# A change to a kernel

A Trainium2 kernel in Tile. Each change is traced through the code before it is run; then its result is given, and at the end why.

## The inputs

From the reference program:

~~~python
D_MODEL = 1024
BATCH = 1
SEQ = 1024
DEPTH = 2
DEC_BATCH = 1
DEC_SEQ = 256
PAST_LEN = 128
GRID_W = 64
HEAD_DIM = 64
N_Q_HEADS = 8
N_KV_HEADS = 2
Q_PER_KV = N_Q_HEADS // N_KV_HEADS
Q_WIDTH = N_Q_HEADS * HEAD_DIM
KV_WIDTH = N_KV_HEADS * HEAD_DIM
SG_GROUPS = 8
SG_GROUP_DIM = 64
SG_WIDTH = SG_GROUPS * SG_GROUP_DIM
CHUNK = 128
Q_BLOCK = 128
D_FF = 2048
CONV_W = 3
ROPE_THETA = 10000.0
EPS = 1e-6
IN_WIDTH = Q_WIDTH + 2 * KV_WIDTH + 2 * SG_WIDTH + 2 * D_MODEL
kernel_name = "hybrid_gqa_gmlp_convffn_encoder"
_drawn_inputs = setup_inputs
def setup_inputs(seed: int = 0) -> dict:
    key = jax.random.key(seed)
    ks = jax.random.split(key, 20)
    f32 = jnp.float32
    def nrm(k, shape, fan_in):
        return jax.random.normal(k, shape, f32) * (fan_in ** -0.5)
    def gain(k, shape):
        return 1.0 + 0.02 * jax.random.normal(k, shape, f32)
    return {
        "x_prompt": jax.random.normal(ks[0], (BATCH, SEQ, D_MODEL), f32),
        "x_sample": jax.random.normal(ks[1], (DEC_BATCH, DEC_SEQ, D_MODEL), f32),
        "attn_norm_g": gain(ks[2], (DEPTH, D_MODEL)),
        "w_in": nrm(ks[3], (DEPTH, D_MODEL, IN_WIDTH), D_MODEL),
        "q_norm_g": gain(ks[4], (DEPTH, HEAD_DIM)),
        "k_norm_g": gain(ks[5], (DEPTH, HEAD_DIM)),
        "sg_norm_g": gain(ks[6], (DEPTH, SG_WIDTH)),
        "sg_w": nrm(ks[7], (DEPTH, SG_GROUPS, CHUNK, CHUNK), CHUNK),
        "sg_b": gain(ks[8], (DEPTH, SG_GROUPS, CHUNK)),
        "w_branch_a": nrm(ks[9], (DEPTH, Q_WIDTH, D_MODEL), Q_WIDTH),
        "w_branch_b": nrm(ks[10], (DEPTH, SG_WIDTH, D_MODEL), SG_WIDTH),
        "w_mix_out": nrm(ks[11], (DEPTH, D_MODEL, D_MODEL), D_MODEL),
        "ffn_norm_g": gain(ks[12], (DEPTH, D_MODEL)),
        "w_up": nrm(ks[13], (DEPTH, D_MODEL, 2 * D_FF), D_MODEL),
        "conv_w": nrm(ks[14], (DEPTH, CONV_W, 2 * D_FF), CONV_W),
        "conv_b": 0.02 * jax.random.normal(ks[15], (DEPTH, 2 * D_FF), f32),
        "w_down": nrm(ks[16], (DEPTH, D_FF, D_MODEL), D_FF),
        "final_norm_g": gain(ks[17], (D_MODEL,)),
    }
def setup_inputs(seed=0):
    import zlib
    import numpy as np
    out = dict(_drawn_inputs(seed))
    spreads = {}
    factors = {'attn_norm_g': 2.934,
     'q_norm_g': 8.0,
     'k_norm_g': 8.0,
     'sg_norm_g': 5.447,
     'sg_b': 5.84,
     'ffn_norm_g': 2.788,
     'conv_b': 2.707,
     'final_norm_g': 2.871}
    for name, (base, spread) in spreads.items():
        noise = np.random.default_rng([zlib.crc32(name.encode()), seed]).standard_normal(out[name].shape)
        drawn = base * np.exp(spread * noise) if base else spread * noise
        out[name] = __import__('jax').numpy.asarray(drawn.astype(out[name].dtype))
    for name, factor in factors.items():
        out[name] = (out[name] * factor).astype(out[name].dtype)
    return out
~~~

## The kernel

This version passes the check below. Parts that the changes do not touch are left out, as marked.

~~~python
import math
from contextlib import ExitStack
import numpy as np
import concourse.bass as bass
import concourse.tile as tile
from concourse import mybir
from concourse._compat import with_exitstack
from concourse.masks import make_identity
F32 = mybir.dt.float32
F32R = mybir.dt.float32r
AF = mybir.ActivationFunctionType
ALU = mybir.AluOpType
AX = mybir.AxisListType
P = 128
D = 1024
S_P, S_S = 1024, 256
NT = S_P + S_S
DEPTH = 2
DFF = 2048
HD = 64
NH = 8
GRID_W = 64
EPS = 1e-6
GO = (0, 512, 1024)
GN = (512, 512, 256)
NTILE = NT // P
TILES_PER_LAYER = 94
CQ, CK, CV, CU, CVS, CGA, CGB = 0, 512, 640, 768, 1280, 1792, 2816
C_ATT, C_FFN, C_FIN, C_SG, C_CW, C_CB = 0, 16, 32, 40, 48, 48 + 192
NCV = 48 + 192 + 64
class FM:
    def __init__(self, alloc, nk, dt, name):
        self.nk, self.dt, self.name, self.alloc = nk, dt, name, alloc
        self.slots = [None, None, None]
    def per(self, g):
        return min(self.nk, 2 if g < 2 else 4)
    def make(self, g):
        if self.slots[g] is None:
            per = self.per(g)
            self.slots[g] = [
                self.alloc([P, per, GN[g]], self.dt, f"{self.name}_{g}_{i}")
                for i in range(self.nk // per)
            ]
        return self
    def slot(self, g, i):
        return self.slots[g][i]
    def ch(self, g, k):
        per = self.per(g)
        return self.slots[g][k // per][:, k % per, :]
    def tok(self, t, k):
# ... lines 51 to 56 stand in the diff
    ctx.enter_context(tc.manual_schedule())
# ... lines 58 to 72 stand in the diff
    nc.vector.memset(ones, 1.0)
    nhalf = cpool.tile([P, 16], F32, name="nhalf")
    nc.vector.memset(nhalf, -0.5)
    cv = cpool.tile([P, NCV], F32, name="cv")
    nc.sync.dma_start(out=cv, in_=cvec)
    class Weights:
        def __init__(self):
            self.nst = 0
            self.nsp = 0
            self.st = {}
            self.hl = {}
        def fetch(self, upto):
            while self.nst < min(upto, DEPTH * TILES_PER_LAYER):
                t = stpool.tile([P, 1024], F32, name=f"st{self.nst}", tag="st")
# ... lines 87 to 89 left out
        def ensure(self, upto):
            while self.nsp < min(upto, DEPTH * TILES_PER_LAYER):
                i = self.nsp
                self.fetch(i + 1)
                st = self.st.pop(i)
                hi = wpool.tile([P, 1024], F32R, name=f"wh{i}", tag="w")
                lo = wpool.tile([P, 1024], F32R, name=f"wl{i}", tag="w")
                nc.scalar.copy(out=hi, in_=st)
                nc.gpsimd.tensor_tensor(out=lo, in0=st, in1=hi.bitcast(F32), op=ALU.subtract)
                self.hl[i] = (hi, lo)
                self.nsp += 1
                self.fetch(i + 4)
        def __getitem__(self, i):
            return self.hl[i]
    W = Weights()
    def wk(i, j, n):
        hi, lo = W[i]
        return hi[:, j * n : (j + 1) * n], lo[:, j * n : (j + 1) * n]
    def mm3(out, whi, wlo, mhi, mlo, start, stop):
        nc.tensor.matmul(out=out, lhsT=whi, rhs=mhi, start=start, stop=False)
        nc.tensor.matmul(out=out, lhsT=whi, rhs=mlo, start=False, stop=False)
        nc.tensor.matmul(out=out, lhsT=wlo, rhs=mhi, start=False, stop=stop)
    def split_hi(out, in_):
        nc.scalar.copy(out=out, in_=in_)
    def split_lo(out, in_, hi, eng):
        eng.tensor_tensor(out=out, in0=in_, in1=hi.bitcast(F32), op=ALU.subtract)
    def rsqrt_small(dst, src, n):
        nc.gpsimd.tensor_tensor(out=dst, in0=src, in1=nhalf[:, :n], op=ALU.pow)
    deferred = []
    def pop_deferred():
        if deferred:
            deferred.pop(0)()
# ... lines 122 to 253 stand in the diff
            xs_dram = xT
# ... lines 255 to 268 stand in the diff
        sgb_t = mpool.tile([P, 4, P], F32, name="sgb_t", tag="m")
        nc.sync.dma_start(out=sgb_t, in_=sgb[l])
        W.ensure(wb0 + 4)
        vsn = []
# ... lines 273 to 288 stand in the diff
            v = smpool.tile([P, 1], F32, name="vv", tag="vv")
            nc.vector.tensor_scalar(
                out=v, in0=ss, scalar1=1.0 / 512, scalar2=EPS, op0=ALU.mult, op1=ALU.add
            )
            r = smpool.tile([P, 1], F32, name="vr", tag="vr")
            rsqrt_small(r, v, 1)
            nc.vector.tensor_scalar_mul(dst, dst, r)
        ushi, uslo = FM(salloc, 4, F32R, "ush"), FM(salloc, 4, F32R, "usl")
# ... lines 297 to 314 stand in the diff
                        rhs=sgw_t[:, c * 256 : (c + 1) * 256], start=True, stop=True,
                    )
# ... lines 317 to 325 left out
            nc.vector.tensor_tensor(out=gu, in0=gu, in1=gate, op=ALU.mult)
            for g in range(3):
                hi = ushi.ch(g, c)
# ... lines 329 to 362 stand in the diff
        rA, rB = [], []
        for i in range(2):
            r = mpool.tile([P, 2, 8, HD], F32, name=f"rope{i}", tag="m")
# ... lines 366 to 368 left out
            if i == 0:
                nc.vector.tensor_scalar_mul(r, r, 1.0 / math.sqrt(HD))
            nc.vector.tensor_tensor(
                out=r, in0=r, in1=gq.unsqueeze(2).to_broadcast([P, 2, 8, HD]), op=ALU.mult
# ... lines 373 to 383 stand in the diff
                out=ss[:, :nh], in_=sq.rearrange("p (h d) -> p h d", d=HD), axis=AX.X, op=ALU.add
            )
            nc.vector.tensor_scalar(
                out=ss[:, :nh], in0=ss[:, :nh], scalar1=1.0 / HD, scalar2=EPS, op0=ALU.mult, op1=ALU.add
# ... lines 388 to 396 left out
            for b in range(2):
                nc.vector.tensor_tensor(
                    out=o4[:, :, :, b], in0=s4[:, :, :, 1 - b],
                    in1=b4[:, :, b].unsqueeze(1).to_broadcast([P, nh, 2, 16]), op=ALU.mult,
# ... lines 401 to 408 stand in the diff
        kvi = wb0 + 28
        kP = [[salloc([P, 1024], F32R, f"kP{h}{j}") for j in range(2)] for h in range(2)]
        kS = salloc([P, 2, 2, 256], F32R, "kS")
        vT = [salloc([P, 4, 2, P], F32R, f"vT{j}") for j in range(3)]
        def kview(h, j, t):
            if t < 8:
# ... lines 415 to 429 stand in the diff
                nc.gpsimd.tensor_tensor(
                    out=kk[:, :, 1, j], in0=kr, in1=kk[:, :, 0, 0].bitcast(F32), op=ALU.subtract
# ... lines 432 to 438 stand in the diff
                        pst[:, (2 * h + j) * P : (2 * h + j + 1) * P],
                        kk[:, h, j].rearrange("p a d -> p (a d)").bitcast(F32), ident,
# ... lines 441 to 447 left out
            else:
                nc.scalar.copy(
# ... lines 450 to 509 stand in the diff
                self.nk = 1024 if t < 8 else 256
                self.p, self.m, self.s = [None, None], [None, None], [None, None]
                self.ps = [None, None]
# ... lines 513 to 519 stand in the diff
                        kk = kP[self.kv][j][:, o : o + w] if self.t < 8 else kS[:, self.kv, j]
                        nc.tensor.matmul(
                            out=ps[:, o : o + w], lhsT=qT[self.t][:, h], rhs=kk,
# ... lines 523 to 529 left out
            def expo(self, a):
                p = salloc([P, 1024], F32, "p")
                s = smpool.tile([P, 1], F32, name="sm", tag="sm")
                nc.scalar.activation(
                    out=p[:, : self.nk], in_=self.ps[a][:, : self.nk], func=AF.Exp, bias=self.m[a],
                    scale=1.0, accum_out=s,
                )
                self.p[a], self.s[a] = p, s
            def scale(self, a):
# ... lines 539 to 544 left out
            def transposes(self, a):
                nb = self.nk // P
                if self.pT is None:
                    self.pT = []
                    for b in range(0, nb, 4):
                        n = min(4, nb)
                        self.pT.append(
                            [salloc([P, n, 256], F32R, "pTh"), salloc([P, n, 256], F32R, "pTl")]
# ... lines 553 to 559 stand in the diff
                        )
                    hi = self.pT[b // 4][0][:, :, a * P : (a + 1) * P]
                    lo = self.pT[b // 4][1][:, :, a * P : (a + 1) * P]
                    nc.scalar.copy(out=hi, in_=ps[:, :n])
                    nc.vector.tensor_tensor(
                        out=lo, in0=ps[:, :n], in1=hi.bitcast(F32), op=ALU.subtract
                    )
            def pv(self):
# ... lines 568 to 574 stand in the diff
                    lhsT = vT[kt // 4][:, kt % 4, self.kv]
                    for j in range(2):
# ... lines 577 to 588 left out
                hi = ohi.tok(self.t, self.hp)
# ... lines 590 to 593 left out
        units = [Unit(t, hp) for t in torder for hp in range(4)]
        for a in range(2):
# ... lines 596 to 601 stand in the diff
                if nx is not None:
                    nx.scores(a)
                u.transposes(a)
                if nx is not None:
                    nx.expo(a)
                    nx.scale(a)
# ... lines 608 to 622 stand in the diff
            b = talloc([P, NT], F32, "tb_s")
# ... lines 624 to 755 stand in the diff
                up_g(j, ps, True)
                round_mid(acts.pop(j // 2 - 1), wi, x)
# ... lines 758 to 777 stand in the diff
    def cols(w, c0, n, ks):
        return w[ks, :, c0 : c0 + n].transpose(1, 0, 2).reshape(P, -1)
# ... lines 780 to 785 left out
    def branch(w, c):
        w4 = w.reshape(4, P, D)
        return np.concatenate([cols(w4, (c + j) * P, P, slice(0, 4)) for j in range(2)], axis=1)
# ... lines 789 to 796 left out
    for i in range(4):
        out.append(cols(w_in, CQ, 512, slice(2 * i, 2 * i + 2)))
    def rnd(w, r):
        wr = w.reshape(-1, P, D)[2 * r : 2 * r + 2]
# ... lines 801 to 810 stand in the diff
        if j >= 2 and j % 2 == 0:
            out.extend(rnd(wd, j // 2 - 1))
        out.append(kblock(wu, (16 + j) * P))
# ... lines 814 to 860 left out
def kernel(**inputs):
# ... lines 862 to 868 left out
    arrays, args = {}, []
    for name in _INS:
        arr = lay[name]
        arrays[f"in_{name}_dram"] = arr
        args.append(
            nc.dram_tensor(f"in_{name}_dram", arr.shape, mybir.dt.from_np(arr.dtype), kind="ExternalInput").ap()
# ... lines 875 to 884 left out
~~~

## The check

Each version is built for the chip and then run in the instruction-level simulator with its race detector on. The run must end, and the outputs must be finite and agree with the reference within bounds. A version can fail by a data race, a semaphore race, a deadlock, NaN or inf, wrong values, a read of memory that it has not written, or a refusal by the build. The simulator fills memory that was never written with NaN and refuses most reads of bytes that still belong to an earlier tile. Tile gives a tile its slot at its first write; tiles of one tag take their slots in the order in which the code first writes them, while other ready work may be reordered; a deadlock over slots is found when the kernel is built.

## Change 1, to the kernel above

~~~diff
--- before.py
+++ after.py
@@ -51,6 +51,13 @@
         g = min(t // 4, 2)
         o = t * P - GO[g]
         return self.ch(g, k)[:, o : o + P]
+class FMR:
+    def __init__(self, hi, lo):
+        self.h, self.l, self.n = hi, lo, 2 * len(hi)
+    def hi(self, k):
+        return self.h[k // 2][:, k % 2]
+    def lo(self, k):
+        return self.l[k // 2][:, k % 2]
 @with_exitstack
 def encoder_trunk(ctx, tc, xT, wts, sgw, sgb, cvec, qkg, rope, yT):
     nc = tc.nc
@@ -58,15 +65,21 @@
     cpool = ctx.enter_context(tc.tile_pool(name="cpool", bufs=1))
     wpool = ctx.enter_context(tc.tile_pool(name="wpool", bufs=8))
     stpool = ctx.enter_context(tc.tile_pool(name="stpool", bufs=3))
-    spool = ctx.enter_context(tc.tile_pool(name="spool", bufs=36))
+    spool = ctx.enter_context(tc.tile_pool(name="spool", bufs=35))
     tpool = ctx.enter_context(tc.tile_pool(name="tpool", bufs=4))
     mpool = ctx.enter_context(tc.tile_pool(name="mpool", bufs=2))
     smpool = ctx.enter_context(tc.tile_pool(name="smpool", bufs=8))
     dpool = ctx.enter_context(tc.tile_pool(name="dpool", bufs=1, space=bass.MemoryType.DRAM))
+    p2 = ctx.enter_context(tc.tile_pool(name="p2", bufs=2, space=bass.MemoryType.PSUM))
+    p1 = ctx.enter_context(tc.tile_pool(name="p1", bufs=4, space=bass.MemoryType.PSUM))
     def salloc(shape, dt, name):
         return spool.tile(shape, dt, name=name, tag="s")
     def talloc(shape, dt, name):
         return tpool.tile(shape, dt, name=name, tag="t")
+    def two():
+        return p2.tile([P, S_P], F32, name="two", tag="two")
+    def one():
+        return p1.tile([P, 512], F32, name="one", tag="one")
     ident = cpool.tile([P, P], F32, name="ident")
     make_identity(nc, ident)
     ones = cpool.tile([P, P], F32, name="ones")
@@ -122,132 +135,142 @@
     def flush_deferred():
         while deferred:
             deferred.pop(0)()
+    rstd_b = cpool.tile([P, NT], F32, name="rstd_b")
+    rstd_t = cpool.tile([P, 16], F32, name="rstd_t")
     class Norm:
-        def __init__(self, x, g, gcol, hhi, hlo, one, final=False):
-            self.x, self.g, self.gcol = x, g, gcol
-            self.hhi, self.hlo, self.one, self.final = hhi, hlo, one, final
-            self.n = GN[g]
-            self.nt = self.n // P
-            self.acc = None
-            self.tail = None
-        def square(self, i):
-            n = self.n
+        def __init__(self, x, gcol, hhi, hlo):
+            self.x, self.gcol, self.hhi, self.hlo = x, gcol, hhi, hlo
+            self.acc = {}
+        def pair(self, g, i):
+            n = GN[g]
+            if self.hhi is not None:
+                self.hhi.make(g)
+                self.hlo.make(g)
+                for k in (2 * i, 2 * i + 1):
+                    xs, hi = self.x.ch(g, k), self.hhi.ch(g, k)
+                    gk = cv[:, self.gcol + k : self.gcol + k + 1]
+                    nc.scalar.activation(out=hi, in_=xs, func=AF.Identity, scale=gk)
+                    nc.vector.scalar_tensor_tensor(
+                        out=self.hlo.ch(g, k), in0=xs, scalar=gk, in1=hi.bitcast(F32),
+                        op0=ALU.mult, op1=ALU.subtract,
+                    )
             sq = talloc([P, 2, n], F32, f"sq{i}")
-            if self.g < 2:
-                src = self.x.slot(self.g, i)
+            if g < 2:
+                src = self.x.slot(g, i)
             else:
                 src = self.x.slot(2, i // 2)[:, 2 * (i % 2) : 2 * (i % 2) + 2, :]
             nc.scalar.activation(out=sq, in_=src, func=AF.Square)
             if i == 0:
-                self.acc = sq
-            elif i < 3:
-                nc.gpsimd.tensor_tensor(out=self.acc, in0=self.acc, in1=sq, op=ALU.add)
+                self.acc[g] = sq
             else:
-                self.tail = sq
-        def stat(self):
-            ps = self.one.tile([P, 512], F32, name="ps_stat", tag="one")
-            for t in range(self.nt):
-                o = t * P
-                parts = [self.acc[:, 0], self.acc[:, 1], self.tail[:, 0], self.tail[:, 1]]
-                for j, a in enumerate(parts):
-                    nc.tensor.matmul(
-                        out=ps[:, t : t + 1], lhsT=a[:, o : o + P], rhs=ones[:, 0:1],
-                        start=(j == 0), stop=(j == 3),
-                    )
+                acc = self.acc[g]
+                nc.gpsimd.tensor_tensor(out=acc, in0=acc, in1=sq, op=ALU.add)
+                if i == 3:
+                    nc.gpsimd.tensor_tensor(out=acc[:, 0], in0=acc[:, 0], in1=acc[:, 1], op=ALU.add)
+        def stat(self, g):
+            nt = GN[g] // P
+            acc = self.acc.pop(g)
+            ps = one()
+            for t in range(nt):
+                nc.tensor.matmul(
+                    out=ps[:, t : t + 1], lhsT=acc[:, 0, t * P : (t + 1) * P], rhs=ones[:, 0:1],
+                    start=True, stop=True,
+                )
             v = smpool.tile([P, 4], F32, name="nv", tag="nv")
-            r = smpool.tile([P, 4], F32, name="nr", tag="nr")
-            nt = self.nt
             nc.vector.tensor_scalar(
                 out=v[:, :nt], in0=ps[:, :nt], scalar1=1.0 / D, scalar2=EPS,
                 op0=ALU.mult, op1=ALU.add,
             )
-            rsqrt_small(r[:, :nt], v[:, :nt], nt)
+            r = rstd_t[:, 4 * g : 4 * g + nt]
+            rsqrt_small(r, v[:, :nt], nt)
             self.diag = talloc([P, 4, P], F32, "diag")
             nc.vector.tensor_tensor(
                 out=self.diag[:, :nt], in0=ident.unsqueeze(1).to_broadcast([P, nt, P]),
-                in1=r[:, :nt].unsqueeze(2).to_broadcast([P, nt, P]), op=ALU.mult,
-            )
-        def apply(self):
-            n = self.n
-            pb = self.one.tile([P, 512], F32, name="ps_b", tag="one")
+                in1=r.unsqueeze(2).to_broadcast([P, nt, P]), op=ALU.mult,
+            )
+        def bcast(self, g):
+            n = GN[g]
+            ps = one()[:, :n]
             nc.tensor.matmul(
-                out=pb[:, :n], lhsT=ones, rhs=self.diag[:, : self.nt].rearrange("p a b -> p (a b)"),
+                out=ps, lhsT=ones, rhs=self.diag[:, : n // P].rearrange("p a b -> p (a b)"),
                 start=True, stop=True,
             )
-            per = 2 if self.g < 2 else 4
-            self.hhi.make(self.g)
-            if not self.final:
-                self.hlo.make(self.g)
+            nc.scalar.copy(out=rstd_b[:, GO[g] : GO[g] + n], in_=ps)
+        def finish(self, g, y):
+            per = self.x.per(g)
+            n = GN[g]
             for i in range(8 // per):
-                xs = self.x.slot(self.g, i)
-                ht = self.hhi.slot(self.g, i) if self.final else talloc([P, per, n], F32, "ht")
+                xs = self.x.slot(g, i)
                 for j in range(per):
                     k = i * per + j
                     nc.vector.scalar_tensor_tensor(
-                        out=ht[:, j], in0=xs[:, j], scalar=cv[:, self.gcol + k : self.gcol + k + 1],
-                        in1=pb[:, :n], op0=ALU.mult, op1=ALU.mult,
+                        out=xs[:, j], in0=xs[:, j], scalar=cv[:, self.gcol + k : self.gcol + k + 1],
+                        in1=rstd_b[:, GO[g] : GO[g] + n], op0=ALU.mult, op1=ALU.mult,
                     )
-                if self.final:
-                    o = i * per * P
-                    nc.sync.dma_start(
-                        out=yT[o : o + per * P, GO[self.g] : GO[self.g] + n].rearrange(
-                            "(c p) n -> p c n", p=P
-                        ),
-                        in_=ht,
-                    )
-                else:
-                    hi = self.hhi.slot(self.g, i)
-                    split_hi(hi, ht)
-                    split_lo(self.hlo.slot(self.g, i), ht, hi, nc.vector if i % 2 else nc.gpsimd)
-    def psum(name):
-        st = ExitStack()
-        big = st.enter_context(tc.tile_pool(name=name + "big", bufs=2, space=bass.MemoryType.PSUM))
-        one = st.enter_context(tc.tile_pool(name=name + "one", bufs=2, space=bass.MemoryType.PSUM))
-        return st, big, one
-    def bigtile(pool):
-        return pool.tile([P, 1536], F32, name="big", tag="big")
-    def onetile(pool):
-        return pool.tile([P, 512], F32, name="one", tag="one")
-    def feature_chunk(ps, wb, ahi, alo, nk, groups=(0, 1, 2)):
-        for g in groups:
-            out = ps[:, GO[g] : GO[g] + GN[g]]
-            for k in range(nk):
-                whi, wlo = wb(k)
-                mm3(out, whi, wlo, ahi.ch(g, k), alo.ch(g, k), k == 0, k == nk - 1)
-    def load_x(src, x):
+                o = i * per * P
+                nc.sync.dma_start(
+                    out=y[o : o + per * P, GO[g] : GO[g] + n].rearrange("(c p) n -> p c n", p=P),
+                    in_=xs,
+                )
+    def feature_group(ps, g, wb, ahi, alo, nk):
+        out = ps[0][:, GO[g] : GO[g] + GN[g]] if g < 2 else ps[1][:, : GN[2]]
+        for k in range(nk):
+            whi, wlo = wb(k)
+            mm3(out, whi, wlo, ahi.ch(g, k), alo.ch(g, k), k == 0, k == nk - 1)
+    def feature_chunk(wb, ahi, alo, nk):
+        ps = (two(), one())
         for g in range(3):
-            x.make(g)
-            per = 2 if g < 2 else 4
-            for i in range(8 // per):
-                nc.sync.dma_start(
-                    out=x.slot(g, i),
-                    in_=src[i * per * P : (i + 1) * per * P, GO[g] : GO[g] + GN[g]].rearrange(
-                        "(c p) n -> p c n", p=P
-                    ),
-                )
+            feature_group(ps, g, wb, ahi, alo, nk)
+        return ps
+    def times(out, ps, in1):
+        return [
+            lambda: nc.vector.tensor_tensor(out=out[:, :S_P], in0=ps[0], in1=in1[:, :S_P], op=ALU.mult),
+            lambda: nc.vector.tensor_tensor(
+                out=out[:, S_P:], in0=ps[1][:, :S_S], in1=in1[:, S_P:], op=ALU.mult
+            ),
+        ]
+    def run(fs):
+        for f in fs:
+            f()
+    def token_rows(ps, t, wi, per, n):
+        for k in range(8):
+            whi, wlo = wk(wi + k // per, k % per, n)
+            nc.tensor.matmul(out=ps, lhsT=hhi.tok(t, k), rhs=whi, start=(k == 0), stop=False)
+            nc.tensor.matmul(out=ps, lhsT=hhi.tok(t, k), rhs=wlo, start=False, stop=False)
+            nc.tensor.matmul(out=ps, lhsT=hlo.tok(t, k), rhs=whi, start=False, stop=(k == 7))
+            yield k
+    def move_x(src, dst, xx, g, load):
+        per = xx.per(g)
+        for i in range(8 // per):
+            d = (src if load else dst)[i * per * P : (i + 1) * per * P, GO[g] : GO[g] + GN[g]].rearrange(
+                "(c p) n -> p c n", p=P
+            )
+            if load:
+                nc.sync.dma_start(out=xx.slot(g, i), in_=d)
+            else:
+                nc.sync.dma_start(out=d, in_=xx.slot(g, i))
     x = FM(salloc, 8, F32, "x0")
-    st, big, one = psum("p0")
+    hhi, hlo = FM(salloc, 8, F32R, "hh0"), FM(salloc, 8, F32R, "hl0")
+    norm = Norm(x, C_ATT, hhi, hlo)
     for g in range(3):
         x.make(g)
-        per = 2 if g < 2 else 4
-        for i in range(8 // per):
-            nc.sync.dma_start(
-                out=x.slot(g, i),
-                in_=xT[i * per * P : (i + 1) * per * P, GO[g] : GO[g] + GN[g]].rearrange(
-                    "(c p) n -> p c n", p=P
-                ),
-            )
+        move_x(xT, None, x, g, True)
         if g == 0:
             W.fetch(3)
-    hhi, hlo = FM(salloc, 8, F32R, "hh0"), FM(salloc, 8, F32R, "hl0")
-    for g in range(3):
-        nm = Norm(x, g, C_ATT, hhi, hlo, one)
-        for i in range(4):
-            nm.square(i)
-        nm.stat()
-        nm.apply()
-        if g == 0:
-            W.ensure(4)
+    for i in range(4):
+        norm.pair(0, i)
+        W.ensure(i + 1)
+    todo = {}
+    for i in range(4):
+        todo[(0, i)] = [lambda i=i: norm.pair(1, i)]
+    todo[(0, 0)].append(lambda: norm.stat(0))
+    todo[(1, 0)] = [lambda: norm.bcast(0)]
+    for i in range(4):
+        todo[(2, i)] = [lambda i=i: norm.pair(2, i)]
+    todo[(1, 3)] = [lambda: norm.stat(1)]
+    todo[(2, 0)].append(lambda: norm.bcast(1))
+    todo[(4, 0)] = [lambda: norm.stat(2)]
+    todo[(5, 0)] = [lambda: norm.bcast(2)]
     for l in range(DEPTH):
         wb0 = l * TILES_PER_LAYER
         if l == 0:
@@ -255,14 +278,7 @@
         else:
             xs_dram = dpool.tile([D, NT], F32, name="xspill")
             for g in range(3):
-                per = 2 if g < 2 else 4
-                for i in range(8 // per):
-                    nc.sync.dma_start(
-                        out=xs_dram[i * per * P : (i + 1) * per * P, GO[g] : GO[g] + GN[g]].rearrange(
-                            "(c p) n -> p c n", p=P
-                        ),
-                        in_=x.slot(g, i),
-                    )
+                move_x(None, xs_dram, x, g, False)
         x = None
         sgw_t = mpool.tile([P, 1024], F32, name="sgw_t", tag="m")
         nc.sync.dma_start(out=sgw_t, in_=sgw[l])
@@ -273,16 +289,16 @@
         for t in range(NTILE):
             if t % 2 == 0:
                 vsn.append(salloc([P, 2, 512], F32, f"vsn{t}"))
-            ps = onetile(one)
-            for k in range(8):
-                whi, wlo = wk(wb0 + k // 2, k % 2, 512)
-                nc.tensor.matmul(out=ps, lhsT=hhi.tok(t, k), rhs=whi, start=(k == 0), stop=False)
-                nc.tensor.matmul(out=ps, lhsT=hhi.tok(t, k), rhs=wlo, start=False, stop=False)
-                nc.tensor.matmul(out=ps, lhsT=hlo.tok(t, k), rhs=whi, start=False, stop=(k == 7))
-                if t == NTILE - 1 and k % 2 == 1:
-                    W.ensure(wb0 + 4 + k // 2 + 1)
+            ps = one()
+            for k in token_rows(ps, t, wb0, 2, 512):
+                if k % 2 == 1:
+                    run(todo.pop((t, k // 2), []))
+                    if t == NTILE - 1:
+                        W.ensure(wb0 + 4 + k // 2 + 1)
             dst = vsn[t // 2][:, t % 2]
-            nc.scalar.activation(out=dst, in_=ps, func=AF.Gelu_apprx_tanh)
+            nc.scalar.activation(
+                out=dst, in_=ps, func=AF.Gelu_apprx_tanh, scale=rstd_t[:, t : t + 1]
+            )
             sq = talloc([P, 512], F32, "vsq")
             ss = smpool.tile([P, 1], F32, name="vss", tag="vss")
             nc.scalar.activation(out=sq, in_=dst, func=AF.Square, accum_out=ss)
@@ -297,18 +313,11 @@
         for g in range(3):
             ushi.make(g)
             uslo.make(g)
-        for c in range(4):
-            wi = wb0 + 4 + c
-            ps = bigtile(big)
-            feature_chunk(ps, lambda k: wk(wi, k, P), hhi, hlo, 8)
-            W.ensure(wi + 4)
-            gu = talloc([P, NT], F32, "gu")
-            nc.scalar.activation(out=gu, in_=ps[:, :NT], func=AF.Gelu_apprx_tanh)
+        def spatial(c, gu):
             gate = talloc([P, NT], F32, "gate")
             for tp in range(NTILE // 2):
-                pso = onetile(one)
+                pso = one()
                 for j in range(2):
-                    t = 2 * tp + j
                     nc.tensor.matmul(
                         out=pso[:, j * 256 : (j + 1) * 256],
                         lhsT=vsn[tp][:, j, c * P : (c + 1) * P],
@@ -329,34 +338,40 @@
                 src = gu[:, GO[g] : GO[g] + GN[g]]
                 split_hi(hi, src)
                 split_lo(uslo.ch(g, c), src, hi, nc.gpsimd)
+        for c in range(4):
+            wi = wb0 + 4 + c
+            ps = feature_chunk(lambda k: wk(wi, k, P), hhi, hlo, 8)
+            W.ensure(wi + 4)
+            gu = talloc([P, NT], F32, "gu")
+            run(times(gu, ps, rstd_b))
+            nc.scalar.activation(out=gu, in_=gu, func=AF.Gelu_apprx_tanh)
+            spatial(c, gu)
         tb_d, ga_d = [], []
         base = wb0 + 8
         for c in range(8):
             gbi = base + 3 * (c // 2) + (0 if c % 2 == 0 else 2)
             wbi = base + 3 * (c // 2) + 1
-            ps = bigtile(big)
-            feature_chunk(ps, lambda k: wk(gbi, k, P), hhi, hlo, 8)
+            ps = feature_chunk(lambda k: wk(gbi, k, P), hhi, hlo, 8)
             if c % 2 == 0:
                 W.ensure(gbi + 4)
             sg = talloc([P, NT], F32, "sgb")
-            nc.scalar.activation(out=sg, in_=ps[:, :NT], func=AF.Sigmoid)
-            ps2 = bigtile(big)
-            feature_chunk(ps2, lambda k: wk(wbi, (c % 2) * 4 + k, P), ushi, uslo, 4)
+            run(times(sg, ps, rstd_b))
+            nc.scalar.activation(out=sg, in_=sg, func=AF.Sigmoid)
+            ps = feature_chunk(lambda k: wk(wbi, (c % 2) * 4 + k, P), ushi, uslo, 4)
             if c % 2 == 1:
                 W.ensure(gbi + 4)
-            tb = talloc([P, NT], F32, "tb")
-            nc.vector.tensor_tensor(out=tb, in0=sg, in1=ps2[:, :NT], op=ALU.mult)
+            run(times(sg, ps, sg))
             d = dpool.tile([P, NT], F32, name=f"tbd{l}_{c}")
-            nc.sync.dma_start(out=d, in_=tb)
+            nc.sync.dma_start(out=d, in_=sg)
             tb_d.append(d)
         ushi = uslo = None
         base = wb0 + 20
         for c in range(8):
-            ps = bigtile(big)
-            feature_chunk(ps, lambda k: wk(base + c, k, P), hhi, hlo, 8)
+            ps = feature_chunk(lambda k: wk(base + c, k, P), hhi, hlo, 8)
             W.ensure(base + c + 4)
             sg = talloc([P, NT], F32, "sga")
-            nc.scalar.activation(out=sg, in_=ps[:, :NT], func=AF.Sigmoid)
+            run(times(sg, ps, rstd_b))
+            nc.scalar.activation(out=sg, in_=sg, func=AF.Sigmoid)
             d = dpool.tile([P, NT], F32, name=f"gad{l}_{c}")
             nc.sync.dma_start(out=d, in_=sg)
             ga_d.append(d)
@@ -373,11 +388,13 @@
             )
             rA.append(r[:, 0])
             rB.append(r[:, 1])
-        def norm_rope(src, nh, i, pos):
+        def norm_rope(src, nh, i, t):
             n = nh * HD
+            pos = t if t < 8 else t - 8
+            rx = rstd_t[:, t : t + 1]
             tmp = talloc([P, 1280], F32, "rt")
             sq, t1 = tmp[:, 0:n], tmp[:, 512 : 512 + n]
-            nc.scalar.activation(out=sq, in_=src, func=AF.Square)
+            nc.scalar.activation(out=sq, in_=src, func=AF.Square, scale=rx)
             ss = smpool.tile([P, 8], F32, name="qss", tag="qss")
             r = smpool.tile([P, 8], F32, name="qr", tag="qr")
             nc.vector.tensor_reduce(
@@ -401,8 +418,9 @@
                 )
             nc.gpsimd.tensor_tensor(out=t1, in0=t1, in1=sq, op=ALU.add)
             t3 = t1.rearrange("p (h d) -> p h d", d=HD)
-            nc.vector.tensor_tensor(
-                out=t3, in0=t3, in1=r[:, :nh].unsqueeze(2).to_broadcast([P, nh, HD]), op=ALU.mult
+            nc.vector.scalar_tensor_tensor(
+                out=t3, in0=t3, scalar=rx, in1=r[:, :nh].unsqueeze(2).to_broadcast([P, nh, HD]),
+                op0=ALU.mult, op1=ALU.mult,
             )
             return t3
         torder = (8, 9, 0, 1, 2, 3, 4, 5, 6, 7)
@@ -415,15 +433,16 @@
                 return kP[h][j][:, t * P : (t + 1) * P]
             return kS[:, h, j, (t - 8) * P : (t - 7) * P]
         def kv_post(t, ps):
-            pos = t if t < 8 else t - 8
+            rx = rstd_t[:, t : t + 1]
             v3 = ps[:, 128:256].rearrange("p (h d) -> p h d", d=HD)
             dst = vT[t // 4][:, t % 4]
-            nc.scalar.copy(out=dst[:, :, 0:HD], in_=v3)
-            nc.vector.tensor_tensor(
-                out=dst[:, :, HD:P], in0=v3, in1=dst[:, :, 0:HD].bitcast(F32), op=ALU.subtract
-            )
-            kr = norm_rope(ps[:, 0:128], 2, 1, pos)
-            kk = talloc([P, 2, 2, 2, HD], F32R, "kk")
+            kr = norm_rope(ps[:, 0:128], 2, 1, t)
+            nc.scalar.activation(out=dst[:, :, 0:HD], in_=v3, func=AF.Identity, scale=rx)
+            nc.vector.scalar_tensor_tensor(
+                out=dst[:, :, HD:P], in0=v3, scalar=rx, in1=dst[:, :, 0:HD].bitcast(F32),
+                op0=ALU.mult, op1=ALU.subtract,
+            )
+            kk = salloc([P, 2, 2, 2, HD], F32R, "kk")
             for j in range(2):
                 nc.scalar.copy(out=kk[:, :, 0, j], in_=kr)
             for j in range(2):
@@ -432,7 +451,7 @@
                 )
             return kk
         def kv_tr(t, kk):
-            pst = onetile(one)
+            pst = one()
             for h in range(2):
                 for j in range(2):
                     nc.tensor.transpose(
@@ -450,60 +469,45 @@
                     out=kS[:, :, :, (t - 8) * P : (t - 7) * P],
                     in_=pst.rearrange("p (h j n) -> p h j n", h=2, j=2),
                 )
-        W.ensure(kvi + 2)
-        pend = None
-        for t in torder:
-            ps = bigtile(big)[:, 0:256]
-            for k in range(8):
-                whi, wlo = wk(kvi + k // 4, k % 4, 256)
-                nc.tensor.matmul(out=ps, lhsT=hhi.tok(t, k), rhs=whi, start=(k == 0), stop=False)
-                nc.tensor.matmul(out=ps, lhsT=hhi.tok(t, k), rhs=wlo, start=False, stop=False)
-                nc.tensor.matmul(out=ps, lhsT=hlo.tok(t, k), rhs=whi, start=False, stop=(k == 7))
-                if t == torder[-1] and k == 3:
-                    W.ensure(kvi + 5)
-            if pend is not None:
-                kv_tr(*pend)
-            pend = (t, kv_post(t, ps))
-        W.ensure(kvi + 6)
         qi = kvi + 2
         qT = {}
         def q_post(t, ps):
-            qr = norm_rope(ps, NH, 0, t if t < 8 else t - 8)
+            qr = norm_rope(ps, NH, 0, t)
             qq = salloc([P, NH, 2, HD], F32R, "qq")
             split_hi(qq[:, :, 0], qr)
             split_lo(qq[:, :, 1], qr, qq[:, :, 0], nc.vector)
             return qq
         def q_tr(t, qq):
             qT[t] = salloc([P, NH, P], F32R, f"qT{t}")
-            pst = bigtile(big)
+            pst = two()
             for h in range(NH):
                 nc.tensor.transpose(
                     pst[:, h * P : (h + 1) * P], qq[:, h].rearrange("p a d -> p (a d)").bitcast(F32), ident
                 )
-            nc.scalar.copy(out=qT[t].rearrange("p h n -> p (h n)"), in_=pst[:, 0:1024])
-        kvpend, pend = pend, None
+            nc.scalar.copy(out=qT[t].rearrange("p h n -> p (h n)"), in_=pst)
+        W.ensure(kvi + 2)
+        pend = []
         for t in torder:
-            ps = onetile(one)
-            for k in range(8):
-                whi, wlo = wk(qi + k // 2, k % 2, 512)
-                nc.tensor.matmul(out=ps, lhsT=hhi.tok(t, k), rhs=whi, start=(k == 0), stop=False)
-                nc.tensor.matmul(out=ps, lhsT=hhi.tok(t, k), rhs=wlo, start=False, stop=False)
-                nc.tensor.matmul(out=ps, lhsT=hlo.tok(t, k), rhs=whi, start=False, stop=(k == 7))
-            if kvpend is not None:
-                kv_tr(*kvpend)
-                kvpend = None
-            if pend is not None:
-                q_tr(*pend)
-            pend = (t, q_post(t, ps))
-        W.ensure(qi + 4 + 4)
-        q_tr(*pend)
+            ps = one()
+            for k in token_rows(ps[:, :256], t, kvi, 4, 256):
+                if t == torder[-1] and k == 3:
+                    W.ensure(kvi + 5)
+            if len(pend) == 3:
+                f, *a = pend.pop(0)
+                f(*a)
+            pend.append((kv_tr, t, kv_post(t, ps)))
+        W.ensure(kvi + 6)
+        for t in torder:
+            ps = one()
+            for k in token_rows(ps, t, qi, 2, 512):
+                if t == torder[-1] and k % 2 == 1:
+                    W.ensure(qi + 4 + k // 2 + 1)
+            while len(pend) >= 2:
+                f, *a = pend.pop(0)
+                f(*a)
+            pend.append((q_tr, t, q_post(t, ps)))
         hhi = hlo = None
-        st.close()
         ohi, olo = FM(salloc, 4, F32R, "oh"), FM(salloc, 4, F32R, "ol")
-        st = ExitStack()
-        psS = st.enter_context(tc.tile_pool(name=f"psS{l}", bufs=2, space=bass.MemoryType.PSUM))
-        psT = st.enter_context(tc.tile_pool(name=f"psT{l}", bufs=2, space=bass.MemoryType.PSUM))
-        psO = st.enter_context(tc.tile_pool(name=f"psO{l}", bufs=2, space=bass.MemoryType.PSUM))
         class Unit:
             def __init__(self, t, hp):
                 self.t, self.hp, self.kv = t, hp, hp // 2
@@ -513,7 +517,7 @@
                 self.pT = None
             def scores(self, a):
                 h = 2 * self.hp + a
-                ps = psS.tile([P, 1024], F32, name="ps_s", tag="s")
+                ps = two()
                 w = min(512, self.nk)
                 for o in range(0, self.nk, w):
                     for j in range(2):
@@ -553,7 +557,7 @@
                         )
                 for b in range(0, nb, 4):
                     n = min(4, nb)
-                    ps = psT.tile([P, 4, P], F32, name="ps_t", tag="t")
+                    ps = one().rearrange("p (a n) -> p a n", n=P)
                     for j in range(n):
                         nc.tensor.transpose(
                             ps[:, j], self.p[a][:, (b + j) * P : (b + j + 1) * P], ident
@@ -568,7 +572,7 @@
                 g = min(self.t // 4, 2)
                 ohi.make(g)
                 olo.make(g)
-                ps = psO.tile([P, 256], F32, name="ps_o", tag="o")
+                ps = one()[:, :256]
                 nb = self.nk // P
                 for b in range(nb):
                     kt = b if self.t < 8 else 8 + b
@@ -596,6 +600,9 @@
             units[0].scores(a)
             units[0].expo(a)
             units[0].scale(a)
+            if pend:
+                f, *args = pend.pop(0)
+                f(*args)
         for i, u in enumerate(units):
             nx = units[i + 1] if i + 1 < len(units) else None
             for a in range(2):
@@ -608,15 +615,7 @@
             if i > 0:
                 units[i - 1].pv()
                 units[i - 1] = None
-        units[-1].pv()
-        units = None
-        kP = kS = vT = qT = None
-        st.close()
-        st, big, one = psum(f"p1{l}")
         x = FM(salloc, 8, F32, f"xm{l}")
-        load_x(xs_dram, x)
-        hhi, hlo = FM(salloc, 8, F32R, "hhf"), FM(salloc, 8, F32R, "hlf")
-        wi = wb0 + 34
         gates = {}
         def load_gates(c):
             a = talloc([P, NT], F32, "ga_s")
@@ -624,132 +623,149 @@
             nc.sync.dma_start(out=a, in_=ga_d[c])
             nc.sync.dma_start(out=b, in_=tb_d[c])
             gates[c] = (a, b)
-        ms = {}
-        def merge(c, tile_i):
-            if c % 2 == 0:
-                ms[c // 2] = [
-                    [salloc([P, 2, 512], F32R, "mh0"), salloc([P, 2, 512], F32R, "ml0")],
-                    [salloc([P, 2, 512], F32R, "mh1"), salloc([P, 2, 512], F32R, "ml1")],
-                ]
-                m2 = salloc([P, 2, 2, 256], F32R, "m2")
-                ms[c // 2].append([m2[:, 0], m2[:, 1]])
-            ps = bigtile(big)
-            feature_chunk(ps, lambda k: wk(tile_i, (c % 2) * 4 + k, P), ohi, olo, 4)
+        def operand(n, name):
+            out = []
+            for g in range(2):
+                out.append(FMR([salloc([P, 2, 512], F32R, f"{name}h{g}") for _ in range(n // 2)],
+                               [salloc([P, 2, 512], F32R, f"{name}l{g}") for _ in range(n // 2)]))
+            s2 = [salloc([P, 2, 2, 256], F32R, f"{name}2") for _ in range(n // 2)]
+            out.append(FMR([a[:, 0] for a in s2], [a[:, 1] for a in s2]))
+            return out
+        def put(op, k, buf):
+            for g in range(3):
+                src = buf[:, GO[g] : GO[g] + GN[g]]
+                split_hi(op[g].hi(k), src)
+                split_lo(op[g].lo(k), src, op[g].hi(k), nc.gpsimd)
+        def merge(c, tile_i, op, k, later):
+            ps = feature_chunk(lambda k: wk(tile_i, (c % 2) * 4 + k, P), ohi, olo, 4)
             a, b = gates.pop(c)
-            nc.vector.tensor_tensor(out=a, in0=a, in1=ps[:, :NT], op=ALU.mult)
-            nc.vector.tensor_tensor(out=a, in0=a, in1=b, op=ALU.add)
-            if c + 2 < 8:
-                load_gates(c + 2)
-            for g in range(3):
-                src = a[:, GO[g] : GO[g] + GN[g]]
-                hi = ms[c // 2][g][0][:, c % 2]
-                split_hi(hi, src)
-                split_lo(ms[c // 2][g][1][:, c % 2], src, hi, nc.gpsimd)
-        def accumulate(acts, g, oc, tile_i, xx):
-            ps = onetile(one)[:, : GN[g]]
-            for k in range(2):
-                whi, wlo = wk(tile_i + oc // 4, (oc % 4) * 2 + k, P)
-                mm3(ps, whi, wlo, acts[g][0][:, k], acts[g][1][:, k], k == 0, k == 1)
+            def fin():
+                put(op, k, a)
+                if c + 2 < 8:
+                    load_gates(c + 2)
+            fs = times(a, ps, a) + [
+                lambda: nc.gpsimd.tensor_tensor(out=a, in0=a, in1=b, op=ALU.add),
+                fin,
+            ]
+            if later:
+                deferred.extend(fs)
+            else:
+                run(fs)
+        def accumulate(op, g, oc, wblock, xx):
+            ps = one()[:, : GN[g]]
+            n = op[g].n
+            for k in range(n):
+                whi, wlo = wblock(oc, k)
+                mm3(ps, whi, wlo, op[g].hi(k), op[g].lo(k), k == 0, k == n - 1)
             dst = xx.ch(g, oc)
             nc.vector.tensor_tensor(out=dst, in0=dst, in1=ps, op=ALU.add)
             pop_deferred()
-        def round_mid(acts, tile_i, xx):
+        def round_mid(op, tile_i, xx):
+            wblock = lambda oc, k: wk(tile_i + oc // 4, (oc % 4) * 2 + k, P)
             for oc in range(8):
                 for g in range(3):
-                    accumulate(acts, g, oc, tile_i, xx)
+                    accumulate(op, g, oc, wblock, xx)
                 if oc % 4 == 3:
                     W.ensure(tile_i + oc // 4 + 4)
             flush_deferred()
-        def round_last(acts, tile_i, xx, mknorm):
-            norms = [mknorm(g) for g in range(3)]
+        def round_last(op, tile_i, xx, nm):
+            n = op[0].n
+            per = 8 // n
+            wblock = lambda oc, k: wk(tile_i + oc // per, (oc % per) * n + k, P)
+            W.ensure(tile_i + n)
             for g in range(3):
                 for oc in range(8):
-                    accumulate(acts, g, oc, tile_i, xx)
-                    if g > 0 and oc == 1:
-                        norms[g - 1].stat()
+                    accumulate(op, g, oc, wblock, xx)
+                    if oc % 2 == 1:
+                        nm.pair(g, oc // 2)
                     if g > 0 and oc == 3:
-                        norms[g - 1].apply()
-                    if oc % 2 == 1:
-                        norms[g].square(oc // 2)
-            W.ensure(tile_i + 2 + 4)
-            norms[2].stat()
-            norms[2].apply()
+                        nm.stat(g - 1)
+                    if g > 0 and oc == 6:
+                        nm.bcast(g - 1)
+                    if g == 2 and oc % per == per - 1:
+                        W.ensure(tile_i + 4 + oc // per + 1)
         load_gates(0)
+        for g in range(3):
+            x.make(g)
+            move_x(xs_dram, None, x, g, True)
+        wi = wb0 + 34
+        m0 = operand(2, "m0")
+        merge(0, wi, m0, 0, False)
+        units[-1].pv()
         load_gates(1)
-        merge(0, wi)
-        merge(1, wi)
+        units = None
+        merge(1, wi, m0, 1, False)
         W.ensure(wi + 4)
-        wi += 1
-        for r in range(4):
-            if r < 3:
-                merge(2 * r + 2, wi)
-                round_mid(ms.pop(r), wi + 1, x)
-                merge(2 * r + 3, wi)
-                W.ensure(wi + 3 + 4)
-                wi += 3
-            else:
-                round_last(ms.pop(r), wi, x, lambda g: Norm(x, g, C_FFN + 8 * l, hhi, hlo, one))
-                wi += 2
-        ohi = olo = None
-        def conv(ps, dst, j):
+        m1 = operand(2, "m1")
+        merge(2, wi + 1, m1, 0, False)
+        merge(3, wi + 1, m1, 1, True)
+        W.ensure(wi + 5)
+        round_mid(m0, wi + 2, x)
+        m0 = None
+        m2 = operand(4, "m2")
+        for c in range(4, 8):
+            merge(c, wi + 4 + (c - 4) // 2, m2, c - 4, c == 7)
+            if c % 2 == 1:
+                W.ensure(wi + 8 + (c - 4) // 2)
+        round_mid(m1, wi + 6, x)
+        kP = kS = vT = qT = m1 = None
+        hhi, hlo = FM(salloc, 8, F32R, "hhf"), FM(salloc, 8, F32R, "hlf")
+        norm = Norm(x, C_FFN + 8 * l, hhi, hlo)
+        round_last(m2, wi + 8, x, norm)
+        wi += 12
+        m2 = ohi = olo = None
+        def conv(ps, j):
+            raw = talloc([P, NT], F32, "raw")
+            dst = talloc([P, NT], F32, "conv")
             c0 = C_CW + l * 96 + j
             w0, w1, w2 = (cv[:, c0 + 32 * i : c0 + 32 * i + 1] for i in range(3))
             bias = cv[:, C_CB + l * 32 + j : C_CB + l * 32 + j + 1]
-            nc.scalar.activation(out=dst, in_=ps[:, :NT], func=AF.Identity, scale=w1, bias=bias)
             def tap(o, n, w, shift):
                 d = dst[:, o : o + n]
                 nc.vector.scalar_tensor_tensor(
-                    out=d, in0=ps[:, o + shift : o + shift + n], scalar=w, in1=d,
+                    out=d, in0=raw[:, o + shift : o + shift + n], scalar=w, in1=d,
                     op0=ALU.mult, op1=ALU.add,
                 )
-            return [
-                lambda: tap(1, S_P - 1, w0, -1),
-                lambda: tap(0, S_P - 1, w2, 1),
+            return dst, times(raw, ps, rstd_b) + [
+                lambda: nc.scalar.activation(out=dst, in_=raw, func=AF.Identity, scale=w1, bias=bias),
+                lambda: tap(1, 511, w0, -1),
+                lambda: tap(512, 512, w0, -1),
+                lambda: tap(0, 512, w2, 1),
+                lambda: tap(512, 511, w2, 1),
                 lambda: tap(S_P + 1, S_S - 1, w0, -1),
                 lambda: tap(S_P, S_S - 1, w2, 1),
             ]
         acts = {}
         gbuf = {}
-        def up_g(j, ps, defer):
-            buf = talloc([P, NT], F32, "cg")
+        def up_g(j, ps, later):
+            buf, fs = conv(ps, j)
             gbuf[j] = buf
-            todo = conv(ps, buf, j)
-            todo.append(lambda: nc.scalar.activation(out=buf, in_=buf, func=AF.Gelu_apprx_tanh))
-            if defer:
-                deferred.extend(todo)
+            fs.append(lambda: nc.scalar.activation(out=buf, in_=buf, func=AF.Gelu_apprx_tanh))
+            if later:
+                deferred.extend(fs)
             else:
-                for f in todo:
-                    f()
+                run(fs)
         def up_v(j, ps):
             if j % 2 == 0:
-                a2 = None
-                acts[j // 2] = [
-                    [salloc([P, 2, 512], F32R, "ah0"), salloc([P, 2, 512], F32R, "al0")],
-                    [salloc([P, 2, 512], F32R, "ah1"), salloc([P, 2, 512], F32R, "al1")],
-                ]
-                a2 = salloc([P, 2, 2, 256], F32R, "a2")
-                acts[j // 2].append([a2[:, 0], a2[:, 1]])
-            buf = talloc([P, NT], F32, "cvv")
-            for f in conv(ps, buf, 16 + j):
-                f()
-            gb_ = gbuf.pop(j)
-            nc.vector.tensor_tensor(out=buf, in0=buf, in1=gb_, op=ALU.mult)
-            for g in range(3):
-                src = buf[:, GO[g] : GO[g] + GN[g]]
-                hi = acts[j // 2][g][0][:, j % 2]
-                split_hi(hi, src)
-                split_lo(acts[j // 2][g][1][:, j % 2], src, hi, nc.gpsimd)
-        psg, psv = bigtile(big), bigtile(big)
+                acts[j // 2] = operand(2, "act")
+            buf, fs = conv(ps, 16 + j)
+            run(fs)
+            nc.vector.tensor_tensor(out=buf, in0=buf, in1=gbuf.pop(j), op=ALU.mult)
+            put(acts[j // 2], j % 2, buf)
+        psg, psv = (two(), one()), (two(), one())
         for g in range(3):
-            feature_chunk(psg, lambda k: wk(wi, k, P), hhi, hlo, 8, groups=(g,))
-            feature_chunk(psv, lambda k: wk(wi + 1, k, P), hhi, hlo, 8, groups=(g,))
+            feature_group(psg, g, lambda k: wk(wi, k, P), hhi, hlo, 8)
+            if g == 0:
+                norm.stat(2)
+            feature_group(psv, g, lambda k: wk(wi + 1, k, P), hhi, hlo, 8)
+            if g == 0:
+                norm.bcast(2)
         up_g(0, psg, False)
         up_v(0, psv)
         W.ensure(wi + 2 + 3)
         wi += 2
         for j in range(1, 16):
-            ps = bigtile(big)
-            feature_chunk(ps, lambda k: wk(wi, k, P), hhi, hlo, 8)
+            ps = feature_chunk(lambda k: wk(wi, k, P), hhi, hlo, 8)
             W.ensure(wi + 4)
             wi += 1
             if j % 2 == 0:
@@ -758,20 +774,26 @@
                 wi += 2
             else:
                 up_g(j, ps, False)
-            ps = bigtile(big)
-            feature_chunk(ps, lambda k: wk(wi, k, P), hhi, hlo, 8)
+            ps = feature_chunk(lambda k: wk(wi, k, P), hhi, hlo, 8)
             W.ensure(wi + 4)
             wi += 1
             up_v(j, ps)
-        last = l == DEPTH - 1
-        if last:
-            yo = FM(salloc, 8, F32, "yo")
-            mk = lambda g: Norm(x, g, C_FIN, yo, None, one, final=True)
+        if l < DEPTH - 1:
+            hhi, hlo = FM(salloc, 8, F32R, "hhn"), FM(salloc, 8, F32R, "hln")
+            norm = Norm(x, C_ATT + 8 * (l + 1), hhi, hlo)
         else:
-            hhi, hlo = FM(salloc, 8, F32R, "hhn"), FM(salloc, 8, F32R, "hln")
-            mk = lambda g: Norm(x, g, C_ATT + 8 * (l + 1), hhi, hlo, one)
-        round_last(acts.pop(7), wi, x, mk)
-    st.close()
+            hhi = hlo = None
+            norm = Norm(x, C_FIN, None, None)
+        round_last(acts.pop(7), wi, x, norm)
+        todo = {
+            (0, 0): [lambda: norm.stat(2)],
+            (1, 0): [lambda: norm.bcast(2)],
+        }
+    norm.finish(0, yT)
+    norm.finish(1, yT)
+    norm.stat(2)
+    norm.bcast(2)
+    norm.finish(2, yT)
 def _pack_weights(w_in, wa, wb, wm, wu, wd):
     w_in = w_in.reshape(8, P, -1)
     out = []
@@ -801,10 +823,13 @@
         a = wr.reshape(2, P, 8, P).transpose(1, 2, 0, 3)
         return [a[:, :4].reshape(P, 1024), a[:, 4:].reshape(P, 1024)]
     out.append(branch(wa, 0))
-    for r in range(4):
-        if r < 3:
-            out.append(branch(wa, 2 * r + 2))
-        out.extend(rnd(wm, r))
+    out.append(branch(wa, 2))
+    out.extend(rnd(wm, 0))
+    out.append(branch(wa, 4))
+    out.append(branch(wa, 6))
+    out.extend(rnd(wm, 1))
+    last = wm.reshape(8, P, 8, P)[4:].transpose(1, 2, 0, 3)
+    out.extend(last[:, 2 * i : 2 * i + 2].reshape(P, 1024) for i in range(4))
     wu = wu.reshape(8, P, -1)
     for j in range(16):
         out.append(kblock(wu, j * P))
~~~

### Trace

1. Inventory, in diff order.
   - `FMR` is added: hi/lo views over two-chunk slots.
   - `spool` goes from 36 to 35 slots of 4096 B. PSUM pools become permanent: `p2` (2 x 4 KiB) and `p1` (4 x 2 KiB).
   - `rstd_b` (5120 B) and `rstd_t` (64 B) are added. `Norm` becomes `pair/stat/bcast/finish`, with rstd applied after the matmuls.
   - The `x`/`hhi`/`hlo` start-up is spread over `todo`.
   - The V-gate loop scales by `rstd_t`. The U and gate chunks go through `times`.
   - `norm_rope`/`kv_post` take `rx`, and `kk` moves to `spool`.
   - The K/V and Q loops share a `pend` list, whose rest is drained in attention's prologue.
   - Attention takes PSUM from `two()`/`one()`.
   - After the unit loop, the final `units[-1].pv()` leaves its place and reappears after `merge(0, ...)`.
   - Merge/round order, FFN conv, the ending and the weight packing change.

2. PSUM space. 2 x 2 banks + 4 x 1 bank = 8 banks, the number the Trainium skill gives. The widest use is the first FFN pair: `psg` and `psv` take two `two` and two `one`; `stat(2)` and `bcast(2)` take one `one` each. That makes four `one`, so it fits.

3. SBUF space. 36 to 35 slots frees 4096 B; `rstd_b` and `rstd_t` add 5184 B, and the `nr` tag is gone. Net growth is below 1.1 KiB. The total includes unprinted tiles and cannot be formed.

4. Start-up order. Does any reader of `rstd_t` or `hhi` precede its writer? Before the loop, `pair(0, 0..3)` writes group 0. At t=0, k=1, `todo[(0,0)]` runs `pair(1,0)`, then `stat(0)`, which writes `rstd_t[:, 0:4]`; the gelu of t=0 follows. `(1,3)` runs `stat(1)` before t=4, and `(4,0)` runs `stat(2)` before t=8. Group 2 of `hhi` is written at t=2 and read from t=8. `bcast(2)` at (5,0) precedes the first `times(gu, ps, rstd_b)`. Every reader has its writer ahead of it.

5. `spool` at start-up: `x` 10, `hhi`+`hlo` 20, `vsn` 5, total 35. Then `ushi`/`uslo` take 10 after `x` was last read by `pair(2,3)`: 20 + 5 + 10 = 35. In the FFN: `hhf`+`hlf` 20, `x` 10, one `act` set 5, total 35. For `acts[1]` at j=2, `round_mid(acts.pop(0), ...)` comes first. The last round holds act 5, x 10 and the new operands 20, again 35. No slot wait points forward.

6. K/V and Q: K/V storage is 4 + 1 + 3 = 8 slots, `hh` 20, at most about 3 `kk`, so 31. In the Q loop group 2 of `hh` dies after t=9 and group 0 after t=3. At trip 5: 16 + 8 + 4 `qT` + 2 `qq` = 30. At trip 9: 8 + 8 + 8 + 2 = 26.
   `pend` after the last trip holds `q_tr` for t=6 and t=7. The prologue `for a in range(2)` pops one each, before any unit with t=6 or 7. Both `qT` are written in time.

7. `times`, `conv` and `kv_post` on operands: PSUM inputs go to VectorE with only one tensor in PSUM. The GpSimd instructions (`acc` add, `a + b`, `split_lo`) have SBUF operands. This agrees with the rule that GpSimd cannot reach PSUM.

8. Attention's ending. `units` has 10 x 4 = 40 entries, and `torder` ends with 7, so `units[39]` is `Unit(7, 3)`. The loop does
   `if i > 0: units[i - 1].pv()`.
   At i=1 it runs the pv of unit 0; at i=20 that of unit 19; at the last trip, i=39, that of unit 38, `Unit(7, 2)`. The pv of unit 39 is not in the loop. Previously `units[-1].pv()` followed it directly, before any merge.

9. What does unit 39's pv write? `hi = ohi.tok(self.t, self.hp)` with t=7, hp=3. Group is min(7//4, 2) = 1, offset 7*128 - 512 = 384. So it writes `ohi.ch(1, 3)[:, 384:512]`, with the matching `olo` columns presumably in the unprinted neighbours. `ch(1,3)` is `slots[1][1][:, 1, :]`. Each unit owns its own (t, hp) square, so no other unit writes those 128 columns.

10. Who reads them, and when? The new order is
    `merge(0, wi, m0, 0, False)`
    `units[-1].pv()`.
    `merge` begins with `ps = feature_chunk(lambda k: wk(tile_i, (c % 2) * 4 + k, P), ohi, olo, 4)`. It is called at once; only the later `fs` list can be deferred, and `later` is False here anyway. `feature_chunk` runs g = 0, 1, 2 through `feature_group`. For g=1, k=3, `mm3` streams `mhi = ahi.ch(1, 3)`, all 512 columns, including 384:512. That matmul is issued before any instruction writes them.

11. Could Tile's dependency tracking close it? It orders accesses as traced: the read comes first and the pv write becomes a write after a read. A semaphore for an earlier write cannot exist, since none was traced. The slot itself was allocated by unit (4, 0)'s pv, so a tile is there, with a hole at those columns. Its bytes are whatever an earlier `spool` tenant left. The read is therefore of bytes this tile has not written, on every schedule and already in layer 0.

12. Does something stall before? At that point: `vT` 3, last unit's `pT` 4, `oh` 10, `x` 10, `m0` 5, total 32 of 35, so the slots suffice. In `tpool`, gates 0 take two slots, gates 2 two more, and `load_gates(1)` reuses gates 0's after `put`, which precedes it. No deadlock is found.

13. Remaining places. `m2` with n=4 takes 10 slots; wm's last round is packed as four tiles of 2 output chunks x 4 k, and `wblock` uses per=2, index `(oc % 2) * 4 + k`, which agrees. The branch/round tile count is 1 + 1 + 2 + 2 + 2 + 4 = 12, matching `wi += 12`. The convolution taps split at 512 with the same edges as before.

14. Weighing. The only fault found is certain: `merge(0)` reads `ohi` group 1, chunk 3, token block 7 before `Unit(7, 3).pv()` has written it. The simulator would most likely refuse this as a read of unwritten or stale bytes, in layer 0; finite wrong values or NaN are the lesser readings of the same fault.

Verdict before the run: it reads memory that it has not written, or goes out of bounds (chance of passing: 4 in 100).

### Result

The version read memory that it had not written, or went out of bounds.

~~~text
RuntimeError: Attempt to read data for sbuf tensor oh_1_1_5779 (id: 695) accessed memory that's potentially conflicting with
  - qT4_3827 (line 76, id: 336)
~~~

## Trying a fix

Step 10 found this fault: `merge(0, ...)` reads all 512 columns of `ohi.ch(1, 3)` before `Unit(7, 3).pv()` writes columns 384 to 511. `oh_1_1` is that slot, `slots[1][1]`; `qT4` is the earlier `spool` tenant whose bytes remain in the unwritten columns.

~~~diff
--- before.py
+++ after.py
@@ -691,6 +691,6 @@
         wi = wb0 + 34
         m0 = operand(2, "m0")
+        units[-1].pv()
         merge(0, wi, m0, 0, False)
-        units[-1].pv()
         load_gates(1)
         units = None
~~~

With `units[-1].pv()` first, all forty units have written their squares of `ohi` and `olo` before `feature_chunk` streams them. `vT` and the last `pT` now end before the `m0` slots are first written, so `spool` pressure falls. The `pv` takes one `one()` and returns it. Gate loads keep their order. The remaining risk is a second fault in the later merge, FFN or ending code, or in left-out lines; recounting the slots and weight tiles shows none. Chance of passing: 89 in 100.

The patched version passed the check.

The run confirms that the order of the last pv and `merge(0, ...)` was the fault, and no second one showed; the patched version was not run on a chip. The patch cures it. It takes back only the placing of the last pv after merge 0, and keeps the rest of the change. Right after the unit loop, the call's former place, would serve too.

## Why change 1 failed

The deciding rule is the stated check: the simulator refuses most reads of bytes that still belong to an earlier tile, and this matmul's read of `ohi` is one of them. Tile orders accesses as the code emits them, so a write emitted after its reader cannot be put ahead of it. Before the change, `units[-1].pv()` stood right after the unit loop and before any merge. A chip would be harmed too (not run): by the code, stale values would enter the merge product.

The trace in hindsight. The forecast before the first run was right. Steps 8 to 10 decided it, and they hold.

False steps:
- Step 11, "allocated by unit (4, 0)'s pv": chunk 3 lies in `slots[1][1]`, first written for chunk 2 by `Unit(4, 2)`; (4, 0) writes chunk 0, in `slots[1][0]`. By (4, 2)'s pv the scores of (4, 3), `qT4`'s last reader, are already issued, which fits the message.
- Step 12, "`vT` 3 ... total 32": t=7 uses kt 0 to 7, so `vT[0]` and `vT[1]`; 2 live, total 31. The slots still suffice.

The result settles which earlier `spool` tenant step 11 left open. Step 9's "presumably" on `olo` rested on left-out lines.

To carry over. When the last call of a software-pipelined loop is moved past a consumer, list the exact chunk and columns that call alone writes, and check whether any instruction emitted ahead of the moved call reads them.
